# A change to a kernel

A Trainium2 kernel in Tile. Each change is traced through the code before it is run; then its result is given, and at the end why.

## The inputs

From the reference program:

~~~python
D_MODEL = 1024
BATCH = 1
SEQ = 256
DEPTH = 2
CTX_LEN = 256
GRID_W = 64
EPS = 1e-6
A_HEADS = 4
A_QK = 128
A_V = 256
A_WIDTH = A_HEADS * A_V
A_CHUNK = 64
F_BIAS_LO = 3.0
F_BIAS_HI = 6.0
B_HEADS = 8
B_QK = 64
B_V = 128
B_WIDTH = B_HEADS * B_V
B_QBLOCK = 128
ROPE_AXIS_DIM = B_QK // 2
ROPE_THETA = 10000.0
C_GROUPS = 4
C_GROUP_DIM = 256
C_WIDTH = C_GROUPS * C_GROUP_DIM
N_BRANCH = 3
COL_SIZES = (
    A_HEADS * A_QK, A_HEADS * A_QK, A_WIDTH, 4 * A_HEADS, A_WIDTH, A_WIDTH,
    B_HEADS * 2 * B_QK, B_HEADS * 2 * B_QK, B_WIDTH, B_WIDTH,
    C_WIDTH, C_WIDTH,
    N_BRANCH * D_MODEL,
)
D_IN = 2 * A_HEADS * A_QK + 3 * A_WIDTH + 4 * A_HEADS + 4 * B_HEADS * B_QK + 2 * B_WIDTH + 2 * C_WIDTH + N_BRANCH * D_MODEL
kernel_name = "hybrid_mlstm_diffattn_fourier_prefix_block"
_drawn_inputs = setup_inputs
def setup_inputs(seed: int = 0) -> dict:
    key = jax.random.key(seed)
    ks = jax.random.split(key, 24)
    f32 = jnp.float32
    nrm = lambda k, shape, s: jax.random.normal(k, shape, f32) * s
    f_base = jnp.linspace(F_BIAS_LO, F_BIAS_HI, A_HEADS, dtype=f32)
    zeros_h = jnp.zeros((A_HEADS,), f32)
    b_if = jnp.concatenate([zeros_h, f_base, zeros_h, f_base])[None, :] + nrm(ks[8], (DEPTH, 4 * A_HEADS), 0.1)
    return {
        "x": nrm(ks[0], (BATCH, SEQ, D_MODEL), 1.0),
        "c": nrm(ks[1], (BATCH, D_MODEL), 1.0),
        "ctx": nrm(ks[2], (BATCH, CTX_LEN, D_MODEL), 1.0),
        "c_ctx": nrm(ks[3], (D_MODEL,), 1.0),
        "norm_w": 1.0 + nrm(ks[4], (DEPTH, D_MODEL), 0.02),
        "w_ada": nrm(ks[5], (DEPTH, D_MODEL, 3 * D_MODEL), 0.5 * D_MODEL ** -0.5),
        "b_ada": nrm(ks[6], (DEPTH, 3 * D_MODEL), 0.02),
        "w_in": nrm(ks[7], (DEPTH, D_MODEL, D_IN), D_MODEL ** -0.5),
        "b_if": b_if,
        "a_norm_w": 1.0 + nrm(ks[9], (DEPTH, A_WIDTH), 0.02),
        "q_norm_w": 1.0 + nrm(ks[10], (DEPTH, B_QK), 0.02),
        "k_norm_w": 1.0 + nrm(ks[11], (DEPTH, B_QK), 0.02),
        "lambda_q1": nrm(ks[12], (DEPTH, B_QK), 0.1),
        "lambda_k1": nrm(ks[13], (DEPTH, B_QK), 0.1),
        "lambda_q2": nrm(ks[14], (DEPTH, B_QK), 0.1),
        "lambda_k2": nrm(ks[15], (DEPTH, B_QK), 0.1),
        "subln_w": 1.0 + nrm(ks[16], (DEPTH, B_V), 0.02),
        "w_a_out": nrm(ks[17], (DEPTH, A_WIDTH, D_MODEL), A_WIDTH ** -0.5),
        "w_b_out": nrm(ks[18], (DEPTH, B_WIDTH, D_MODEL), B_WIDTH ** -0.5),
        "w_c_out": nrm(ks[19], (DEPTH, C_WIDTH, D_MODEL), C_WIDTH ** -0.5),
        "w_out": nrm(ks[20], (DEPTH, D_MODEL, D_MODEL), D_MODEL ** -0.5),
    }
def setup_inputs(seed=0):
    import zlib
    import numpy as np
    out = dict(_drawn_inputs(seed))
    spreads = {}
    factors = {'norm_w': 8.0,
     'b_ada': 2.995,
     'a_norm_w': 8.0,
     'q_norm_w': 8.0,
     'k_norm_w': 8.0,
     'lambda_q1': 8.0,
     'lambda_k1': 6.671,
     'lambda_q2': 6.597,
     'lambda_k2': 8.0,
     'subln_w': 8.0}
    for name, (base, spread) in spreads.items():
        noise = np.random.default_rng([zlib.crc32(name.encode()), seed]).standard_normal(out[name].shape)
        drawn = base * np.exp(spread * noise) if base else spread * noise
        out[name] = jnp.asarray(drawn.astype(out[name].dtype))
    for name, factor in factors.items():
        out[name] = (out[name] * factor).astype(out[name].dtype)
    return out
~~~

## The kernel

This version passes the check below. Parts that the changes do not touch are left out, as marked.

~~~python
import math
from contextlib import ExitStack
import numpy as np
import concourse.bass as bass
import concourse.tile as tile
from concourse import mybir
from concourse._compat import with_exitstack
F32 = mybir.dt.float32
F32R = mybir.dt.float32r
ACTF = mybir.ActivationFunctionType
ALU = mybir.AluOpType
AX = mybir.AxisListType
# ... lines 13 to 16 left out
DEPTH = 2
# ... lines 18 to 22 left out
MAINB = 3
SIDEB = 5
RAWB = 4
WB = 3
ACTIVE = 5
LAG = 3
BACKLOG0 = 1500.0
BACKLOG1 = 1500.0
BACKLOGW = 4000.0
SEM_NS = 60.0
# ... lines 33 to 42 stand in the diff
GATE_HEAD = (1, 0)
S_ORDER = ((0, 1, 2, 3), (1, 0, 3, 2))
def a_parts(d, stream):
    o = S_ORDER[d]
    if stream == 0:
        return [(o[0], 0, 256, 0), (o[1], 128 * o[1], 128, 256)]
    return [(o[0], 256, 256, 0), (o[1], 256, 256, 256), (o[2], 256, 256, 512), (o[3], 128 * o[3], 128, 768)]
def shape_constants():
# ... lines 51 to 59 left out
    row = np.repeat(np.arange(rows, dtype=np.float32), 64)
    col = np.tile(np.arange(64, dtype=np.float32), rows)
    inv = (np.float32(10000.0) ** (-np.arange(0, 32, 2, dtype=np.float32) / np.float32(32))).astype(np.float32)
# ... lines 63 to 74 left out
    for g in range(4):
        for j in range(2):
            first[32 * g + j, 130 + j] = 1.0
            misc[32 * g + j, 256 + 128 * j:256 + 128 * (j + 1)] = 0.5
    return {"k_dft1": dft1, "k_dft2": dft2, "k_rope": rope, "k_first": first, "k_misc": misc}
class Clocks:
# ... lines 81 to 86 stand in the diff
            e, at = self.wrote.get(n, (engine, 0.0))
            if e != engine:
                start = max(start, at)
        for n in outs:
            for e, at in self.read.get(n, {}).items():
                if e != engine:
                    start = max(start, at)
        self.t[engine] = end = start + cost
        for n in ins:
            self.read.setdefault(n, {})[engine] = end + SEM_NS
# ... lines 97 to 102 stand in the diff
        if len(r) > bufs:
            self.read[name] = {"": self.last(r[-1 - bufs])}
    def last(self, n):
        return max([self.wrote.get(n, ("", 0.0))[1]] + list(self.read.get(n, {}).values()))
class Paced:
    def __init__(self, engine, clocks, key):
        self.engine, self.clocks, self.key = engine, clocks, key
# ... lines 110 to 115 stand in the diff
            if "out" not in k:
                outs.append(a[0])
            ins = [v for v in tiles if all(v is not o for o in outs)]
            size = [int(np.prod(v.shape[1:])) for v in tiles]
            n = max(size)
            on, rn = [o.name for o in outs], [v.name for v in ins if v.name not in ("hTh", "hTl")]
            c = self.clocks
            if name == "dma_start":
                at = c.book(self.key, [], rn, 1040 if self.key == "pool" else 60, 0)
                q = self.key + " queue"
                c.t[q] = max([at, c.t.get(q, 0.0)] + [c.last(o) for o in on]) + 4 * n * outs[0].shape[0] / 290
                for o in on:
                    c.wrote[o] = ("dma", c.t[q] + 2000)
            elif self.key == "dve":
                pointers = any(z == 1 for z in size) and n > 1
                c.book("dve", on, rn, 68 + 60 * pointers + (2.1 if "scan" in name else 1.042) * n, 95)
            elif self.key == "act":
                psum = any(v.name[:2] in ("ps", "pm") for v in ins)
                c.book("act", on, rn, (52 if psum else 93) + 0.833 * n, 125)
            else:
                c.book("pool", on, rn, 300 + (165 if "tensor_tensor" in name else 1) * n, 100)
# ... lines 137 to 139 left out
def hybrid_kernel(ctx: ExitStack, tc: tile.TileContext, t):
    nc = tc.nc
    x_in, ctx_in, out = t["x"], t["ctx"], t["out"]
    est = Clocks()
    clocks = est.t
    vector, scalar = Paced(nc.vector, est, "dve"), Paced(nc.scalar, est, "act")
    gpsimd, sync = Paced(nc.gpsimd, est, "pool"), Paced(nc.sync, est, "sync")
    const = ctx.enter_context(tc.tile_pool(name="const", bufs=1))
    wp = ctx.enter_context(tc.tile_pool(name="wp", bufs=1))
    gp = ctx.enter_context(tc.tile_pool(name="gp", bufs=1))
    sp = ctx.enter_context(tc.tile_pool(name="sp", bufs=1))
    pp = ctx.enter_context(tc.tile_pool(name="pp", bufs=1, space=PSUM))
    dp = ctx.enter_context(tc.tile_pool(name="dp", bufs=1, space=DRAM))
    ctx.enter_context(tc.manual_schedule())
    def after(ns):
        return clocks["pe"] + ns
# ... lines 156 to 162 stand in the diff
        uid[0] += 1
        return f"{s}_{uid[0]}"
    def ctile(shape, dt, tag):
        return const.tile(shape, dt, tag=tag, name=nm(tag))
    def gen(shape, dt, name):
        return gp.tile(shape, dt, tag="g", name=nm(name), bufs=NGEN)
    def gen_pair(shape, name):
        if 8 * int(np.prod(shape[1:])) <= 4128:
            p = gen([shape[0], 2] + shape[1:], F32R, name)
            return p[:, 0], p[:, 1]
        return gen(shape, F32R, name), gen(shape, F32R, name)
# ... lines 174 to 203 stand in the diff
        vector.transpose(out=b.rearrange("p b g j -> p g b j"), in_=src.rearrange("p g (i b) -> p g b i", b=4))
        d = dp.tile([128, 128 * groups], F32, tag="flip", name=nm("flip"), bufs=FLIPB)
        gpsimd.dma_start(out=d, in_=b.rearrange("p b g j -> p (b g j)"))
        return d
    def flip_in(d, r):
        gpsimd.dma_start(out=r.rearrange("p (a n) -> p a n", a=4), in_=d.rearrange("(a i) (b n) -> (i b) a n", a=4, b=4))
    def flip(src, name):
        r = gen([128, 128 * src.shape[1]], F32, name)
        d = flip_out(src, r)
# ... lines 213 to 216 left out
    def split_turned(r, T):
        split(r.rearrange("p (a g j) -> p g a j", a=4, j=32), *(T[:, z].rearrange("p (g a j) -> p g a j", a=4, j=32)
                                                              for z in range(2)))
    def gated(T, G):
        t4 = T.rearrange("p (a i h j) -> p h i a j", a=4, h=2, j=32)
        for h in range(2):
            g = G[:, h, :].rearrange("p (i a j) -> p i a j", a=4, j=32)
# ... lines 224 to 226 left out
    def load_x(i):
        xt[i] = gen([128, 1024], F32, "xt")
        src = ctx_in if i < 2 else x_in
        r0 = 128 * (i % 2)
        sync.dma_start(out=xt[i], in_=src[0, r0:r0 + 128, :])
# ... lines 232 to 238 left out
    mask = misc[:, 0:256].rearrange("p (d b) -> p d b", d=2)
# ... lines 240 to 245 left out
    def load_dft():
# ... lines 247 to 252 left out
        split(a, d1[:, 0], d1[:, 1])
        yield 0
        d2 = gen([128, 2, 512], F32R, "dft2")
        split(b, d2[:, 0], d2[:, 1])
# ... lines 257 to 273 left out
    scalar.activation(out=th, in_=ccol, func=ACTF.Tanh, scale=0.5)
    th2 = ctile([128, 16], F32, "th2")
    vector.scalar_tensor_tensor(th2, th, 1.0, ccol, op0=ALU.add, op1=ALU.mult)
    for j in range(2):
        vector.tensor_scalar(sct[:, :, j:j + 1], th2[:, 8 * j:8 * j + 8].unsqueeze(2), 0.5, None, op0=ALU.mult)
# ... lines 279 to 282 left out
    lam_init = [0.8 - 0.6 * math.exp(-0.3 * l) for l in range(DEPTH)]
    def param_cols():
        ps = ps_side()
# ... lines 286 to 293 left out
        gpsimd.tensor_tensor(ss, ss, chalf.to_broadcast(shape), op=ALU.pow)
# ... lines 295 to 298 left out
        for src, dst in ((0, 0), (1, 64), (2, 32), (3, 96)):
# ... lines 300 to 344 left out
    def ada_mm(raws, brow, dst):
        ps = ps_side()
# ... lines 347 to 349 left out
        vector.tensor_tensor(dst, ps, brow, op=ALU.add)
# ... lines 351 to 355 left out
    def ada_finish(l, pc, ks=slice(0, 8)):
        if l not in abt:
            abt[l] = small([128, 2, 8, 2], "ab", 2)
        ab = abt[l]
        pv = pc.rearrange("p (w k j) -> p w k j", w=2, j=2)
        nw = nwcol[:, l, ks].unsqueeze(2)
        vector.tensor_copy(ab[:, 1, ks], pv[:, 0])
        vector.scalar_tensor_tensor(ab[:, 0, ks], pv[:, 1], 1.0, nw.to_broadcast([128, nw.shape[1], 2]),
                                       op0=ALU.add, op1=ALU.mult)
    def ada_gen(l, pieces):
        acc = small([128, 32], "adac", 1)
# ... lines 367 to 389 left out
    def gate_bc(l, c0, stm):
        gb = small([128, 256], "gb", 2)
        ps = ps_side()
        mm(ps[:, 0:256], selb[:, stm, :], grow[l][:, c0:c0 + 256], True, True)
        scalar.copy(gb, ps[:, 0:256])
# ... lines 395 to 397 left out
    def norm_stats(tiles):
        outs, sums = [], []
        for x_ in tiles:
            outs.append(gen([128, 1024], F32, "junk"))
            sums.append(small([128, 1], "nss", 4))
            scalar.activation(out=outs[-1], in_=x_, func=ACTF.Square, accum_out=sums[-1])
            rstd_of(sums[-1], D, [128, 1])
        for x_, o, ss in zip(tiles, outs, sums):
            vector.tensor_scalar(o, x_, ss, None, op0=ALU.mult)
        return outs
    def norm_apply(l, i, src, base):
# ... lines 409 to 411 left out
        for k in range(4):
            kk = base + k
            if k < 2:
                scalar.activation(out=tmp[:, k, :], in_=src[:, k, :], func=ACTF.Identity,
                                     scale=ab[:, 0, kk, st:st + 1], bias=ab[:, 1, kk, st:st + 1])
            else:
                vector.tensor_scalar(tmp[:, k, :], src[:, k, :], ab[:, 0, kk, st:st + 1], ab[:, 1, kk, st:st + 1],
                                        op0=ALU.mult, op1=ALU.add)
        hi = hTh[:, base:base + 4, 128 * i:128 * i + 128]
        scalar.copy(hi, tmp)
        return lambda: vector.tensor_tensor(hTl[:, base:base + 4, 128 * i:128 * i + 128], tmp, f32(hi),
                                               op=ALU.subtract)
    def transpose_half(xs, b):
        ps = ps_side()
        v = ps.rearrange("p (k n) -> p k n", k=4)
        for k in range(4):
            transpose(v[:, k, :], xs[:, 128 * (4 * b + k):128 * (4 * b + k + 1)], ident)
        return v
    plan = []
# ... lines 431 to 436 stand in the diff
        c = 0
        for s, n in srcs:
            if form == "rows":
                for g in range(2):
                    sync.dma_start(out=r[:, 2 * g:2 * g + 2, c:c + n],
                                   in_=s[512 * p + 256 * g:512 * p + 256 * g + 256, :].rearrange("(p u) f -> p u f", u=2))
            else:
                sync.dma_start(out=r[:, :, c:c + n], in_=s[512 * p:512 * (p + 1), :].rearrange("(k p) f -> p k f", p=128))
            c += n
        made[i] = r[:, :, 0:c]
# ... lines 447 to 452 stand in the diff
        est.rotate("wl", WB, lo.name)
        h, lo = h[:, :, 0:n], lo[:, :, 0:n]
        made[i] = (h, lo)
        if plan[i][2] == "cols":
            r = r.rearrange("p k (f u) -> p k u f", u=2)
            h, lo = (v.rearrange("p k (u f) -> p k u f", u=2) for v in (h, lo))
        split(r, h, lo)
    limit = [0]
    def split_to(n):
        while emitted["split"] < n:
            emit_split(emitted["split"])
            emitted["split"] += 1
        limit[0] = n
    def prefetch(i, held):
        end = min(len(plan), limit[0])
        while emitted["split"] < min(i + WB - held, end):
            while emitted["raw"] < min(emitted["split"] + RAWB, end):
                emit_raw(emitted["raw"])
                emitted["raw"] += 1
            emit_split(emitted["split"])
            emitted["split"] += 1
    cursor = [0]
    def next_piece(held=0):
        i = cursor[0]
        cursor[0] += 1
        prefetch(i, held)
        return made.pop(i)
    def wcols(w, *cols, form=None):
        srcs = [(w[:, c:c + n], n) for c, n in cols]
        plan.append((0, srcs, form))
        plan.append((1, srcs, form))
    def three(o, a, b, first, last):
# ... lines 485 to 487 left out
        mm(o, al, bh, False, last)
    def hslice(kt, t0, n):
        return hTh[:, kt, t0:t0 + n], hTl[:, kt, t0:t0 + n]
    def fm_chunk(rhs, evac, ntok, bank=ps_main, step=4):
# ... lines 492 to 499 left out
        for p in range(2):
            wh, wl = next_piece()
            for k0, u in [(a, b) for a in range(0, 4, step) for b in range(2)]:
                if outs[u] is None:
                    outs[u] = bank()[:, 0:ntok[u]]
                for k in range(k0, k0 + step):
                    three(outs[u], (wh[:, k, 128 * u:128 * u + 128], wl[:, k, 128 * u:128 * u + 128]),
# ... lines 507 to 514 left out
    def tm_chunk(lhs, tiles, evac, single=False, step=4):
        n = 1 if single else 2
        pairs = [tiles[i:i + n] for i in range(0, len(tiles), n)]
# ... lines 518 to 520 left out
        if single:
            w = {p: next_piece(p) for p in range(2)}
            todo.sort(key=lambda q: q[1])
        for p, a, k0 in todo:
            if p not in w:
                w[p] = next_piece()
            wh, wl = w[p]
            pr = pairs[a]
            if outs[a] is None:
                m = wh.shape[2]
                outs[a] = ps_main()[:, 0:m * max(n, 512 // m)].rearrange("p (t f) -> p t f", f=m)
            for b, i in enumerate(pr):
                for k in range(k0, k0 + step):
                    three(outs[a][:, b, :], lhs(4 * p + k, i), (wh[:, k, :], wl[:, k, :]),
# ... lines 535 to 574 left out
    def layer(l, P):
        last = l == DEPTH - 1
        T0 = 256 if last else 0
        NTOK = 512 - T0
        TILES = [2, 3] if last else [0, 1, 2, 3]
        NTL = len(TILES)
        w_in = t["w_in"][l]
        ST = {}
        def packed(name, i):
            if NTOK == 512:
                return gen([128, 2, NTOK], F32, name)
            if i % 2 == 0:
                ST["half", name] = gen([128, 4, NTOK], F32, name)
            return ST["half", name][:, 2 * (i % 2):2 * (i % 2) + 2, :]
        def tail(s, key, g, src):
            T = yield from flip(src, key + "T")
            yield from gated(T, s["G"])
            ST[key][g] = s["G"]
        def gates_side():
# ... lines 594 to 598 left out
            vector.tensor_scalar(pre, ps, P["bcol"], None, op0=ALU.add)
            e = gen([128, 512], F32, "lse")
            f = pre[64:128, :]
            scalar.activation(out=e[64:128, :], in_=f, func=ACTF.Abs)
            scalar.activation(out=e[64:128, :], in_=e[64:128, :], func=ACTF.Exp, scale=-1.0)
            scalar.activation(out=e[64:128, :], in_=e[64:128, :], func=ACTF.Ln, bias=1.0)
            lm = gen([64, 2, 512], F32, "lfm")
            lf, m = lm[:, 0, :], lm[:, 1, :]
            vector.scalar_tensor_tensor(lf, f, 0.0, e[64:128, :], op0=ALU.min, op1=ALU.subtract)
# ... lines 608 to 611 left out
            scan(m[F, :], lf[F, :], ig[F, :], 0.0, op0=ALU.add, op1=ALU.max)
            yield 0
            scan(m[B, rev_c], lf[B, rev_c], ig[B, rev_c], 0.0, op0=ALU.add, op1=ALU.max)
            scan(m[B, rev_x], lf[B, rev_x], ig[B, rev_x], m[B, 0:1], op0=ALU.add, op1=ALU.max)
            Rc, Rx = gen([64, 384], F32, "Rc"), gen([64, 896], F32, "Rx")
            at = gen([64, 512], F32, "at")
            def cum(p, rev, o, src, init):
                n = src.shape[-1]
                if rev:
                    o, src = o[:, ::-1], src[:, ::-1]
                scan(o, cones[p, :].to_broadcast([32, n]), src, init, op0=ALU.mult, op1=ALU.add)
            for p, d in ((F, 0), (B, 1)):
                pc = {q[0]: q for q in a_parts(d, 0)}
                for st, t0, n, o in a_parts(d, 1):
# ... lines 626 to 636 left out
                    vector.tensor_tensor(at[p, 128 * st:128 * st + 128], ig[p, 128 * st:128 * st + 128], own,
                                            op=ALU.subtract)
                for z, Rz in ((0, Rc), (1, Rx)):
                    for st, t0, n, o in a_parts(d, z):
                        vector.tensor_tensor(Rz[p, o:o + n], Rz[p, o:o + n], m[p, t0:t0 + n], op=ALU.subtract)
            dR = dp.tile([8, 1280], F32, tag="dR", name=nm("dR"), bufs=2)
            for z in range(2):
                if not last:
# ... lines 645 to 647 left out
            yield when(at, m)
            acol = small([128, 4, 2, 4], "acol", 1)
            ecol = small([128, 4, 2, 4], "ecol", 1)
            for src, dst, ex in ((at, acol, False), (m, ecol, True)):
                ps = ps_side()
                v = ps[:, 0:256].rearrange("p (i c) -> p i c", c=64)
                for i in range(4):
                    transpose(v[:, i, :], src[:, 128 * i:128 * i + 128], ident[0:64, 0:64])
                v = v.rearrange("p i (d c) -> p i d c", d=2)[:, :, :, 0:4]
                if ex:
                    scalar.activation(out=dst, in_=v, func=ACTF.Exp, scale=-1.0)
                else:
                    vector.tensor_scalar(dst, v, -1.0, None, op0=ALU.mult)
            ST["acol"], ST["ecol"] = acol, ecol
        def a_proj(h):
            s = {}
            def oz():
                G = packed("Ga", h)
                to = gen([128, 2, NTOK], F32, "to")
                def evo(u, ps):
                    scalar.activation(out=to[:, u, :], in_=ps, func=ACTF.Tanh, scale=0.5)
# ... lines 669 to 676 stand in the diff
                yield from oz()
                drain(normers)
            vh = gen([128, 4, 258], F32R, "vh")
            vl = gen([128, 4, 258], F32R, "vl")
            s["v"] = (vh, vl)
            scalar.copy(vh[:, :, 256:258], ones_pair.unsqueeze(1).to_broadcast([128, 4, 2]))
            scalar.copy(vl[:, :, 256:258], zero4[:, 0:2].unsqueeze(1).to_broadcast([128, 4, 2]))
            def evv(a, pr, ps):
                n = len(pr)
                split(ps[:, 0:n, 0:256], vh[:, pr[0]:pr[0] + n, 0:256], vl[:, pr[0]:pr[0] + n, 0:256])
                if gates:
                    scalar.copy(gpad[:, pr[0], :].rearrange("p (b a x) -> p a b x", a=2, b=2)[:, :, :, 0:4],
# ... lines 689 to 696 left out
            def ev(u, ps):
                if u == 0:
                    split(ps, qkh[:, 0, 0:NTOK], qkl[:, 0, 0:NTOK])
                else:
                    split(ps, qkh[:, 1, :], qkl[:, 1, :], scale=128.0 ** -0.5)
            def rhs(u, kt):
                return hslice(kt, T0, NTOK) if u == 0 else hslice(kt, 0, 512)
            todo.append(fm_chunk(rhs, ev, (NTOK, 512), *((ps_side, 2) if start else ())))
            if start:
                for q in range(4):
                    more = quarter(q + 1) if q < 3 else iter(())
                    for g, n, then in START:
                        for _ in range(n):
                            next(todo[g])
                        if then:
                            next(more, None)
# ... lines 713 to 718 left out
            if "G" not in s:
                yield from oz()
        def a_side(h):
            s = ST["a", h]
            (qkh, qkl), (vh, vl) = s["qk"], s["v"]
            while "acol" not in ST:
                yield after(1000)
            acol, ecol, dR = ST["acol"], ST["ecol"], ST["dR"]
            def load_R(z, d):
                Rt = gen([128, 896], F32, "Rb")
                o, n = (0, 384) if z == 0 else (384, 896)
                gpsimd.dma_start(out=Rt[:, 0:n], in_=dR[4 * d + h:4 * d + h + 1, o:o + n].to_broadcast([128, n]))
                return Rt
            units = [(z, d) for z in ((1,) if last else (0, 1)) for d in range(2)]
            Rn = {0: load_R(*units[0])}
            if last:
                St = gen([128, 4, NTOK], F32, "S")
                S = [St[:, j, :] for j in range(4)]
            else:
                St = [gen([128, 2, NTOK], F32, "S") for _ in range(2)]
                S = [St[j // 2][:, j % 2, :] for j in range(4)]
            Sd = gen([128, 4, 2, 128], F32, "Sd")
            for j in range(4):
# ... lines 742 to 752 stand in the diff
            def weigh(ui):
                z, d = units[ui]
                parts = a_parts(d, z)
                n = (384, 896)[z]
                R = Rn.pop(ui)
                if ui + 1 < len(units):
                    Rn[ui + 1] = load_R(*units[ui + 1])
                for st, t0, w, o in parts:
                    scalar.activation(out=R[:, o:o + w], in_=R[:, o:o + w], func=ACTF.Relu, scale=-1.0,
                                         bias=acol[:, st, d, h:h + 1])
                yield 0
                scalar.activation(out=R[:, 0:n], in_=R[:, 0:n], func=ACTF.Exp, scale=-1.0)
                where = {}
                for st, t0, w, o in parts:
# ... lines 767 to 769 left out
                    for c0, c1 in zip(cuts, cuts[1:]):
                        src = Sd[:, st, d, :] if c0 == 128 * st else S[st][:, c0 - T0:c1 - T0]
                        r = R[:, o + c0 - t0:o + c1 - t0]
                        vector.tensor_tensor(r, r, src, op=ALU.mult)
                        yield 0
                Ah, Al = gen([128, 896], F32R, "Ah"), gen([128, 896], F32R, "Al")
                split(R[:, 0:n], Ah[:, 0:n], Al[:, 0:n])
                return Ah, Al, where, when(Ah, Al)
            def weighted_sum(ui, Ah, Al, where, i):
                z, d = units[ui]
                ps = ps_side()
                ss = [q[0] for q in a_parts(d, z) if (q[0], i) in where]
                for q, st in enumerate(ss):
# ... lines 783 to 796 stand in the diff
                if ui + 1 < len(units):
                    nxt = yield from weigh(ui + 1)
                yield now[3]
                for i in (2 * units[ui][0], 2 * units[ui][0] + 1):
                    weighted_sum(ui, *now[:3], i)
                    yield when()
            hs = small([128, 4], "hs", 4)
            junk = small([128, 256], "junk", 1)
            for i in TILES:
                scalar.activation(out=junk, in_=H[:, i, :], func=ACTF.Square, accum_out=hs[:, i:i + 1])
            i0 = TILES[0]
            yield rstd_of(hs[:, i0:4], 256, [128, NTL])
            for i in TILES:
                vector.tensor_scalar(H[:, i, :], H[:, i, :], hs[:, i:i + 1], None, op0=ALU.mult)
            while "G" not in s:
                yield after(1000)
            yield when(H)
            if FLIP_H:
                s["tail"] = launch(tail(s, "ya", h, H[:, i0:4, :].rearrange("p i (h f) -> p (i h) f", h=2)), True)
                return
            for dh in range(0 if FLIP_H else 2):
                ps = ps_side()
                for q, i in enumerate(TILES):
                    transpose(ps[:, 128 * q:128 * q + 128], H[:, i, 128 * dh:128 * dh + 128], ident)
                g = s["G"][:, dh, :]
                b = 8 * l + 2 * h + dh
                vector.scalar_tensor_tensor(g, ps[:, 0:NTOK], awcol[:, b:b + 1], g, op0=ALU.mult, op1=ALU.mult)
                yield when()
            ST["ya"][h] = s["G"]
        def b_proj(g):
            s = {}
            if last:
# ... lines 829 to 833 left out
            def evq(a, pr, ps):
                scalar.copy(Q[:, 2 * a:2 * a + 2, :], ps)
            def evk(a, pr, ps):
                scalar.copy(K[:, 2 * a:2 * a + 2, :], ps)
            yield from tm_chunk(hlhs, TILES, evq)
            yield from tm_chunk(hlhs, [0, 1, 2, 3], evk)
            vt = [gen([128, 4, 256], F32R, "vt") for _ in range(2)]
            def evv(a, pr, ps):
                for hd in range(2):
                    split(ps[:, :, 128 * hd:128 * hd + 128], vt[hd][:, 2 * a:2 * a + 2, 0:128],
                          vt[hd][:, 2 * a:2 * a + 2, 128:256])
            yield from tm_chunk(hlhs, [0, 1, 2, 3], evv)
            s["Q"], s["K"], s["v"] = Q, K, vt
            ST["b", g] = s
            s["rec"] = launch(b_side(g))
# ... lines 849 to 855 stand in the diff
            wb, cw, sw = wts
            if has_ctx:
                v = X[:, 0:2, :].rearrange("p t (s f) -> p (t s) f", f=64)
                vector.tensor_tensor(v, v, wb.unsqueeze(1).to_broadcast([128, 8, 64]), op=ALU.mult)
            x0 = nt - 2
            yield 0
            tmp = gen([128, 2, 256], F32, "rtmp")
            for tt in range(2):
# ... lines 864 to 866 left out
                for hh in range(2):
                    vector.tensor_tensor(tv[:, :, :, hh, :], xv[:, :, :, 1 - hh, :],
                                            sv[:, :, hh, :].unsqueeze(1).to_broadcast([128, 4, 2, 16]), op=ALU.mult)
                yield 0
                c = X[:, x0 + tt, :].rearrange("p (s f) -> p s f", f=64)
                vector.tensor_tensor(c, c, cw[:, tt, :].unsqueeze(1).to_broadcast([128, 4, 64]), op=ALU.mult)
                yield 0
            vector.tensor_tensor(X[:, x0:nt, :], X[:, x0:nt, :], tmp, op=ALU.add)
        def b_side(g):
# ... lines 876 to 880 left out
            st = small([128, 32], "bst", 4)
            qs = st[:, 0:nq]
            ks = st[:, 16:32]
            for X, n, ss in ((K, 4, ks), (Q, NTL, qs)):
                sq = gen([128, n, 256], F32, "sq")
                scalar.activation(out=sq, in_=X, func=ACTF.Square)
                yield 0
                vector.tensor_reduce(ss, sq.rearrange("p t (s f) -> p (t s) f", f=64), axis=AX.X, op=ALU.add)
                at = rstd_of(ss, 64, [128, 4 * n])
                yield 0
            yield at
            kv = K.rearrange("p t (s f) -> p (t s) f", f=64)
            vector.tensor_tensor(kv, kv, ks.unsqueeze(2).to_broadcast([128, 16, 64]), op=ALU.mult)
            qsc = small([128, 2, 16], "qsc", 4)
# ... lines 895 to 898 left out
            yield from rope(Q, NTL, P["q"], not last)
            yield when(K, Q)
            def qk_load(hd):
                (dk, dq), b = flips[hd]
                flip_in(dk, b[:, 0:512])
                flip_in(dq, b[:, 512:512 + NTOK])
                return b
            flips, loads = [], {}
            if FLIP_K:
                for hd in range(2):
                    b = gen([128, 1024], F32, "qkf")
                    c = slice(128 * hd, 128 * hd + 128)
                    flips.append(((flip_out(K[:, :, c], b[:, 0:512]), flip_out(Q[:, :, c], b[:, 512:512 + NTOK])), b))
                yield when(*flips[0][0])
                loads[0] = qk_load(0)
            def qk_transpose(X, nt, n, name):
                T = gen([128, 2, n], F32R, name)
                if FLIP_K:
                    o = 512 * (name == "qT")
                    split_turned(loads[hd][:, o:o + n], T)
                    return T
                ps = ps_side()
                for i in range(nt):
                    transpose(ps[:, 128 * i:128 * i + 128], X[:, i, 128 * hd:128 * hd + 128], ident)
                split(ps[:, 0:n], T[:, 0, :], T[:, 1, :])
                return T
            O = (s["O"] if last else gen([128, NTL, 256], F32, "O")).rearrange("p t (h f) -> p t h f", h=2)
            os_ = small([128, NTL * 2], "os", 4)
            def softmax(hd, i, p2, n):
                c0 = 4 * i + 2 * hd
                mx = small([128, 2], "mx", 4)
# ... lines 930 to 934 left out
                ll = small([128, 2], "ll", 4)
                for m_ in range(2):
                    scalar.activation(out=Pt[:, m_, 0:n], in_=p2[m_][:, 0:n], func=ACTF.Exp,
                                         scale=qsc[:, 0, c0 + m_:c0 + m_ + 1], bias=mx[:, m_:m_ + 1],
                                         accum_out=ll[:, m_:m_ + 1])
                scoring[0] = False
                yield when(ll, Pt, banks=0)
                ri = small([128, 2], "ri", 8)
                vector.reciprocal(ri, ll)
                vector.scalar_tensor_tensor(ri[:, 1:2], ri[:, 1:2], ll[:, 0:1], P["nlam"], op0=ALU.mult, op1=ALU.mult)
                vector.scalar_tensor_tensor(Pt[:, 0, 0:n], Pt[:, 1, 0:n], ri[:, 1:2], Pt[:, 0, 0:n],
                                               op0=ALU.mult, op1=ALU.add)
                if FLIP_W:
                    return (flip_out(Pt[:, 0, 0:n].rearrange("p (g f) -> p g f", f=128), Pt[:, 1, 0:n]), Pt), ri, 0
                return Pt, ri, when(Pt)
            def w_transpose(Pt, n):
                W = gen([128, 2, 512], F32R, "W")
                if FLIP_W:
# ... lines 953 to 957 left out
                split(ps[:, 0:n], W[:, 0, 0:n], W[:, 1, 0:n])
                return W
            def pv(hd, i, W, n, r):
                ps = ps_side()
                nk = n // 128
                for k in range(nk):
                    for z, m in ((0, 256), (1, 128)):
# ... lines 965 to 974 stand in the diff
                cur = None
                if it is not None and it[1] == 0:
                    hd = it[0]
                    if FLIP_K:
                        yield when(loads[hd])
                    kT = qk_transpose(K, 4, 512, "kT")
                    yield 0
                    qT = qk_transpose(Q, NTL, NTOK, "qT")
                    at_qk = when(qT, kT, banks=2)
                if len(pend) == LAG or it is None and pend:
                    cur = pend.pop(0)
# ... lines 986 to 988 left out
                if it is not None:
                    hd, i = it
                    n = 256 if TILES[i] < 2 else 512
                    yield at_qk
                    while scoring[0]:
# ... lines 994 to 1001 left out
                    Pt, ri, at = yield from softmax(hd, i, p2, n)
                    pend.append([hd, i, Pt, at, n, ri[:, 0:1]])
                    if FLIP_K and (hd, i) == (0, NTL - 2):
                        loads[1] = qk_load(1)
                for p in pend[:-1] if it is not None else pend:
                    if FLIP_W and not p[3]:
# ... lines 1008 to 1011 left out
                if cur is not None:
# ... lines 1013 to 1015 left out
            yield rstd_of(os_, 128, [128, NTL * 2])
            ov = O.rearrange("p t h f -> p (t h) f")
            vector.tensor_tensor(ov, ov, os_.unsqueeze(2).to_broadcast([128, NTL * 2, 128]), op=ALU.mult)
            while "G" not in s:
                yield after(1000)
            yield when(O)
            if FLIP_O:
                s["tail"] = launch(tail(s, "yb", g, ov), True)
                return
            for hd in range(0 if FLIP_O else 2):
                ps = ps_side()
                for i in range(NTL):
                    transpose(ps[:, 128 * i:128 * i + 128], O[:, i, hd, :], ident)
                gg = s["G"][:, hd, :]
                vector.scalar_tensor_tensor(gg, ps[:, 0:NTOK], slcol[:, l:l + 1], gg, op0=ALU.mult, op1=ALU.mult)
                yield when()
            ST["yb"][g] = s["G"]
        def c_proj(g):
            s = {}
            Uh, Ul = gen_pair([128, NTL, 256], "U")
            def evu(a, pr, ps):
                F = gen([128, 2, 384], F32, "fold")
                scalar.copy(F[:, :, 256:384], ps[:, :, 128:256])
                for c, op in ((0, ALU.add), (128, ALU.subtract)):
                    vector.tensor_tensor(F[:, :, c:c + 128], ps[:, :, 0:128], F[:, :, 256:384], op=op)
                split(F[:, :, 0:256], Uh[:, 2 * a:2 * a + 2, :], Ul[:, 2 * a:2 * a + 2, :])
            yield from tm_chunk(hlhs, TILES, evu)
            s["U"] = (Uh, Ul)
            ST["c", g] = s
            s["rec"] = launch(c_side(g))
# ... lines 1046 to 1052 stand in the diff
            s = ST["c", g]
            Uh, Ul = s["U"]
            if "dft" not in ST:
                ST["dft"] = yield from load_dft()
            dft1h, dft1l, dft2h, dft2l = ST["dft"]
            yield when(Uh, Ul)
            ns = NTL // 2
            mw = 129 if ns == 2 else 130
            Th, Tl = gen_pair([128, 2, 2, ns, mw], "T")
            if mw > 129:
                for T in (Th, Tl):
                    scalar.copy(T[:, :, :, 0, 129], zero4[:, 0:4].rearrange("p (a b) -> p a b", a=2))
            for dh in range(2):
                for q in range(ns):
                    ps = ps_side()
                    for k in range(2):
                        c = slice(128 * dh, 128 * dh + 128)
# ... lines 1070 to 1076 stand in the diff
            yield when(Th, Tl, banks=2)
            for eh in range(2):
                pq = []
                for cs in range(2):
                    ps = ps_side()
                    c = slice(256 * cs + 128 * eh, 256 * cs + 128 * eh + 128)
                    three(ps[:, 0:mw * ns], (dft2h[:, c], dft2l[:, c]),
                          (Th[:, eh, cs].rearrange("p s m -> p (s m)"), Tl[:, eh, cs].rearrange("p s m -> p (s m)")),
                          True, True)
                    pq.append(ps[:, 0:mw * ns].rearrange("p (s m) -> p s m", s=ns)[:, :, 0:129])
                YQ = gen([128, ns, 386], F32, "YQ")
                Y, Qs = YQ[:, :, 0:256], YQ[:, :, 256:385]
                scalar.copy(Qs, pq[1])
                vector.tensor_tensor(Y[:, :, 0:129], pq[0], Qs, op=ALU.subtract)
                vector.tensor_tensor(Y[:, :, 255:128:-1], pq[0][:, :, 1:128], Qs[:, :, 1:128], op=ALU.add)
                gg = s["G"][:, eh, :].rearrange("p (s m) -> p s m", s=ns)
                vector.tensor_tensor(gg, Y, gg, op=ALU.mult)
                yield when(banks=2)
            ST["yc"][g] = s["G"]
        yacc = {}
        def merge(states, ahead, key, first, final):
            ys = {}
            def split_y(q):
                yh, yl = ys[q] = gen_pair([128, 2, NTOK], "y")
                y = ST[key].pop(q)
                if key == "ya" and FLIP_H:
                    for u in range(2):
                        b = 8 * l + 2 * q + u
                        split(y[:, u, :], yh[:, u, :], yl[:, u, :], scale=awcol[:, b:b + 1])
                elif key == "yb" and FLIP_O:
                    split(y, yh, yl, scale=slcol[:, l:l + 1])
                else:
                    split(y, yh, yl)
            def spread(g, every):
                for n, _ in enumerate(g):
                    q = len(ys)
                    if q < 4 and q in ST[key] and n % every == 0:
                        split_y(q)
                    yield
            def gate(dd):
                tt = packed("mt", dd)
                tts[dd] = tt
                def evm(u, ps):
                    scalar.activation(out=tt[:, u, :], in_=ps, func=ACTF.Tanh, scale=0.5)
                yield from spread(fm_chunk(hrhs(T0, NTOK), evm, NTOK), 3)
# ... lines 1122 to 1126 left out
            for dd in range(4):
                if not ahead:
                    yield from gate(dd)
                tt = tts.pop(dd)
                if first:
                    yacc[dd] = packed("yacc", dd)
                if final:
                    yfin[dd] = gen_pair([128, 2, NTOK], "yf")
                def evz(u, ps, tt=tt, dd=dd):
                    if first:
                        vector.scalar_tensor_tensor(yacc[dd][:, u, :], tt[:, u, :], 1.0, ps, op0=ALU.add, op1=ALU.mult)
                        return
                    vector.scalar_tensor_tensor(tt[:, u, :], tt[:, u, :], 1.0, ps, op0=ALU.add, op1=ALU.mult)
                    vector.tensor_tensor(yacc[dd][:, u, :], yacc[dd][:, u, :], tt[:, u, :], op=ALU.add)
                    if final:
                        split(yacc[dd][:, u, :], yfin[dd][0][:, u, :], yfin[dd][1][:, u, :])
                def rhs(u, kt):
                    while len(ys) <= kt // 2:
# ... lines 1145 to 1147 left out
                yield from spread(fm_chunk(rhs, evz, NTOK), 1)
# ... lines 1149 to 1151 left out
        def w_out_main(after):
            def lhs(kt, i):
                yh, yl = yfin[kt // 2]
                c = 128 * i - T0
                return yh[:, kt % 2, c:c + 128], yl[:, kt % 2, c:c + 128]
            if not last:
                for i in TILES:
                    xn[i] = gen([128, 1024], F32, "xn")
            for stm, cc in [(a, b) for a in ((1,) if last else (1, 0)) for b in range(4)]:
# ... lines 1161 to 1255 left out
        ps = ps_side()
# ... lines 1257 to 1299 left out
    def do(L, l, kind, i):
        ST = L["ST"]
# ... lines 1302 to 1368 left out
~~~

## The check

Each version is built for the chip and then run in the instruction-level simulator with its race detector on. The run must end, and the outputs must be finite and agree with the reference within bounds. A version can fail by a data race, a semaphore race, a deadlock, NaN or inf, wrong values, a read of memory that it has not written, or a refusal by the build. The simulator fills memory that was never written with NaN and refuses most reads of bytes that still belong to an earlier tile. Tile gives a tile its slot at its first write; tiles of one tag take their slots in the order in which the code first writes them, while other ready work may be reordered; a deadlock over slots is found when the kernel is built.

## Change 1, to the kernel above

~~~diff
--- before.py
+++ after.py
@@ -33,10 +33,10 @@
 READY_NS = 400.0
 SIDE_NS = 500.0
 ORDER0 = "A0 A1 A2 A3 B0 C0 C1 B1 C2 C3 B2 M0 B3 M2 M1 W0"
-ORDER1 = "A0 B0 A1 B1 A2 A3 C0 B2 B3 M0 C1 C2 C3 M1 M2 W0"
-FLIP_H, FLIP_O, FLIP_K, FLIP_W = True,True,False,False
+ORDER1 = "A0 B0 A1 B1 A2 A3 C0 B2 B3 M0 C1 C2 C3 M2 M1 W0"
+FLIP_H, FLIP_O, FLIP_K, FLIP_W = True, True, True, True
 FLIPB = 12
-AHEAD = ((0, 1, 1), (1, 1, 0))
+AHEAD = ((0, 1, 1), (1, 1, 1))
 TURN0 = (1, 0)
 START = ((0, 4, 1), (0, 4, 1), (1, 2, 0), (1, 2, 0))
 GATES = 16
@@ -81,6 +81,33 @@
     def __init__(self):
         self.t = {"pe": 0.0, "dve": 0.0, "act": 0.0, "pool": 0.0, "sync": 0.0}
         self.wrote, self.read, self.ring = {}, {}, {}
+        self.held = []
+    def later(self, due, tiles, fn):
+        names = {v.name for v in tiles}
+        for n in names:
+            self.read.setdefault(n, {})["later"] = due + 1200
+        self.held.append((due, names, fn))
+    def emit_held(self, chosen):
+        pick, names = [], set()
+        for q in reversed(self.held):
+            if q in chosen or q[1] & names:
+                pick.insert(0, q)
+                names |= q[1]
+        for q in pick:
+            self.held.remove(q)
+        for q in pick:
+            for n in q[1]:
+                self.read.get(n, {}).pop("later", None)
+            q[2]()
+    def settle(self, names):
+        chosen = [q for q in self.held if q[1] & names]
+        if chosen:
+            self.emit_held(chosen)
+    def elapse(self):
+        now = max(self.t["pe"], self.t["dve"])
+        chosen = [q for q in self.held if q[0] <= now]
+        if chosen:
+            self.emit_held(chosen)
     def book(self, engine, outs, ins, cost, tail):
         start = self.t[engine]
         for n in outs + ins:
@@ -97,6 +124,10 @@
         for n in outs:
             self.wrote[n] = (engine, end + tail + SEM_NS)
         return end
+    def clear(self, tag, bufs):
+        r = self.ring.get(tag, [])
+        if len(r) >= bufs:
+            self.settle({r[-bufs]})
     def rotate(self, tag, bufs, name):
         r = self.ring.setdefault(tag, [])
         r.append(name)
@@ -110,6 +141,9 @@
     def __getattr__(self, name):
         f = getattr(self.engine, name)
         def call(*a, **k):
+            if self.key == "dve":
+                self.clocks.elapse()
+            self.clocks.settle({v.name for v in list(a) + list(k.values()) if hasattr(v, "shape") and hasattr(v, "name")})
             args = list(a) + list(k.values())
             tiles = [v for v in args if hasattr(v, "shape") and hasattr(v, "name")]
             outs = [k[o] for o in ("out", "accum_out") if o in k]
@@ -156,7 +190,9 @@
     def when(*tiles, banks=1):
         r = est.ring.get("ps", [])
         old = r[-SIDEB:][:banks] if len(r) >= SIDEB else []
-        return max([0.0] + [est.wrote[v.name][1] for v in tiles if v.name in est.wrote] + [est.last(n) for n in old]) + READY_NS
+        held = [est.read[v.name]["later"] for v in tiles if "later" in est.read.get(v.name, {})]
+        return max([0.0] + held + [est.wrote[v.name][1] for v in tiles if v.name in est.wrote] +
+                   [est.last(n) for n in old]) + READY_NS
     uid = [0]
     normers = []
     def nm(s):
@@ -174,30 +210,41 @@
     def small(shape, tag, bufs=2, dt=F32):
         return sp.tile(shape, dt, tag=tag, name=nm(tag), bufs=bufs)
     def ps_main():
+        est.clear("pm", MAINB)
         b = pp.tile([128, 512], F32, tag="pm", name=nm("pm"), bufs=MAINB)
         est.rotate("pm", MAINB, b.name)
         return b
     def ps_side():
+        est.clear("ps", SIDEB)
         b = pp.tile([128, 512], F32, tag="ps", name=nm("ps"), bufs=SIDEB)
         est.rotate("ps", SIDEB, b.name)
         return b
     def f32(ap):
         return ap.bitcast(F32)
     def mm(o, a, b, start, stop):
+        est.elapse()
+        est.settle({o.name, a.name, b.name})
         n = int(np.prod(b.shape[1:]))
         ins = [v.name for v in (a, b) if v.name not in ("hTh", "hTl")]
-        est.book("pe", [o.name], ins, max(n * 0.4167 + 2.5, 27) * (4 if b.dtype == F32 else 1) / (128 // o.shape[0]), 160)
+        est.book("pe", [o.name], ins, max((n * 0.4453 + 4) * (4 if b.dtype == F32 else 1), 105) * o.shape[0] / 128 * a.shape[0] / 128, 160)
         nc.tensor.matmul(out=o, lhsT=a, rhs=b, start=start, stop=stop)
     def transpose(o, a, idn):
-        est.book("pe", [o.name], [a.name], 112, 160)
+        est.elapse()
+        est.settle({o.name, a.name})
+        est.book("pe", [o.name], [a.name], 109, 160)
         nc.tensor.transpose(o, a, idn)
+    def ready(*tiles):
+        return max(est.wrote.get(v.name, ("", 0.0))[1] for v in tiles)
+    def later(src, tiles, fn):
+        est.later(ready(src), (src,) + tuple(tiles), fn)
     def split(src, hi, lo, scale=None):
         if scale is None:
             scalar.copy(hi, src)
-            vector.tensor_tensor(lo, src, f32(hi), op=ALU.subtract)
+            later(hi, (src, lo), lambda: vector.tensor_tensor(lo, src, f32(hi), op=ALU.subtract))
         else:
             scalar.activation(out=hi, in_=src, func=ACTF.Copy, scale=scale)
-            vector.scalar_tensor_tensor(lo, src, scale, f32(hi), op0=ALU.mult, op1=ALU.subtract)
+            later(hi, (src, lo), lambda: vector.scalar_tensor_tensor(lo, src, scale, f32(hi), op0=ALU.mult,
+                                                                      op1=ALU.subtract))
     def flip_out(src, b):
         groups = src.shape[1]
         b = b.rearrange("p (b g j) -> p b g j", b=4, j=32)
@@ -431,6 +478,7 @@
     made = {}
     emitted = {"raw": 0, "split": 0}
     def emit_raw(i):
+        est.clear("raw", RAWB)
         r = wp.tile([128, 4, 256 + GATES], F32, tag="raw", name=nm("raw"), bufs=RAWB)
         est.rotate("raw", RAWB, r.name)
         p, srcs, form = plan[i]
@@ -447,6 +495,8 @@
     def emit_split(i):
         r = made[i]
         n = r.shape[2]
+        est.clear("wh", WB)
+        est.clear("wl", WB)
         h = wp.tile([128, 4, 256 + GATES], F32R, tag="wh", name=nm("wh"), bufs=WB)
         lo = wp.tile([128, 4, 256 + GATES], F32R, tag="wl", name=nm("wl"), bufs=WB)
         est.rotate("wh", WB, h.name)
@@ -669,8 +719,10 @@
                 yield from fm_chunk(hrhs(T0, NTOK), evo, NTOK)
                 def evz(u, ps):
                     scalar.activation(out=G[:, u, :], in_=ps, func=ACTF.Tanh, scale=0.5)
-                    vector.scalar_tensor_tensor(G[:, u, :], G[:, u, :], 1.0, ps, op0=ALU.add, op1=ALU.mult)
-                    vector.scalar_tensor_tensor(G[:, u, :], to[:, u, :], 1.0, G[:, u, :], op0=ALU.add, op1=ALU.mult)
+                    def finish():
+                        vector.scalar_tensor_tensor(G[:, u, :], G[:, u, :], 1.0, ps, op0=ALU.add, op1=ALU.mult)
+                        vector.scalar_tensor_tensor(G[:, u, :], to[:, u, :], 1.0, G[:, u, :], op0=ALU.add, op1=ALU.mult)
+                    later(G, (ps, to), finish)
                 yield from fm_chunk(hrhs(T0, NTOK), evz, NTOK)
                 s["G"] = G
             if l and h == 0:
@@ -742,11 +794,13 @@
                 ps = ps_side()
                 three(ps[:, 0:NTOK], (qkh[:, 1, 128 * j:128 * j + 128], qkl[:, 1, 128 * j:128 * j + 128]),
                       (qkh[:, 0, 0:NTOK], qkl[:, 0, 0:NTOK]), True, True)
-                scalar.copy(S[j], ps[:, 0:NTOK])
-                if j in TILES:
-                    c = 128 * j - T0
-                    vector.tensor_tensor(Sd[:, j], ps[:, c:c + 128].unsqueeze(1).to_broadcast([128, 2, 128]), mask,
-                                            op=ALU.mult)
+                def finish(j=j, ps=ps):
+                    scalar.copy(S[j], ps[:, 0:NTOK])
+                    if j in TILES:
+                        c = 128 * j - T0
+                        vector.tensor_tensor(Sd[:, j], ps[:, c:c + 128].unsqueeze(1).to_broadcast([128, 2, 128]), mask,
+                                                op=ALU.mult)
+                later(ps, (S[j], Sd), finish)
                 yield when()
             H = gen([128, 4, 256], F32, "H")
             rr = small([128, 2, 4, 1], "rr", 4)
@@ -783,14 +837,16 @@
                     o = where[st, i]
                     three(ps[:, 0:258], (Ah[:, o:o + 128], Al[:, o:o + 128]), (vh[:, st, :], vl[:, st, :]),
                           q == 0, q == len(ss) - 1)
-                r = rr[:, d, i, :]
-                vector.tensor_scalar(r, ps[:, 256:257], -1.0, ecol[:, i, d, h:h + 1], op0=ALU.mult, op1=ALU.max)
-                vector.tensor_tensor(r, r, ps[:, 256:257], op=ALU.max)
-                vector.reciprocal(r, r)
-                if d == 0:
-                    scalar.activation(out=H[:, i, :], in_=ps[:, 0:256], func=ACTF.Copy, scale=r)
-                else:
-                    vector.scalar_tensor_tensor(H[:, i, :], ps[:, 0:256], r, H[:, i, :], op0=ALU.mult, op1=ALU.add)
+                def finish():
+                    r = rr[:, d, i, :]
+                    vector.tensor_scalar(r, ps[:, 256:257], -1.0, ecol[:, i, d, h:h + 1], op0=ALU.mult, op1=ALU.max)
+                    vector.tensor_tensor(r, r, ps[:, 256:257], op=ALU.max)
+                    vector.reciprocal(r, r)
+                    if d == 0:
+                        later(r, (ps, H), lambda: scalar.activation(out=H[:, i, :], in_=ps[:, 0:256], func=ACTF.Copy, scale=r))
+                    else:
+                        vector.scalar_tensor_tensor(H[:, i, :], ps[:, 0:256], r, H[:, i, :], op0=ALU.mult, op1=ALU.add)
+                later(ps, (rr, H), finish)
             nxt = yield from weigh(0)
             for ui in range(len(units)):
                 now = nxt
@@ -849,7 +905,8 @@
             G = packed("Gb", g)
             def evz(u, ps):
                 scalar.activation(out=G[:, u, :], in_=ps, func=ACTF.Tanh, scale=0.5)
-                vector.scalar_tensor_tensor(G[:, u, :], G[:, u, :], 1.0, ps, op0=ALU.add, op1=ALU.mult)
+                later(G, (ps,), lambda: vector.scalar_tensor_tensor(G[:, u, :], G[:, u, :], 1.0, ps, op0=ALU.add,
+                                                                     op1=ALU.mult))
             yield from fm_chunk(hrhs(T0, NTOK), evz, NTOK)
             s["G"] = G
         def rope(X, nt, wts, has_ctx):
@@ -965,10 +1022,16 @@
                         mm(ps[:, 0:m], W[:, z, 128 * k:128 * k + 128], vt[hd][:, k, 0:m], k == 0 and z == 0,
                            k == nk - 1 and z == 1)
                 o = O[:, i, hd, :]
-                scalar.activation(out=o, in_=ps[:, 0:128], func=ACTF.Copy, scale=r)
-                vector.scalar_tensor_tensor(o, ps[:, 128:256], r, o, op0=ALU.mult, op1=ALU.add)
-                junk = small([128, 256], "junk", 1)[:, 0:128]
-                scalar.activation(out=junk, in_=o, func=ACTF.Square, accum_out=os_[:, 2 * i + hd:2 * i + hd + 1])
+                def finish():
+                    scalar.activation(out=o, in_=ps[:, 0:128], func=ACTF.Copy, scale=r)
+                    later(o, (ps, os_), more)
+                def more():
+                    vector.scalar_tensor_tensor(o, ps[:, 128:256], r, o, op0=ALU.mult, op1=ALU.add)
+                    later(o, (os_,), square)
+                def square():
+                    junk = small([128, 256], "junk", 1)[:, 0:128]
+                    scalar.activation(out=junk, in_=o, func=ACTF.Square, accum_out=os_[:, 2 * i + hd:2 * i + hd + 1])
+                later(ps, (o, os_), finish)
             items = [(hd, i) for hd in range(2) for i in range(NTL)]
             pend = []
             for it in items + [None] * LAG:
@@ -1046,7 +1109,8 @@
             G = packed("Gc", g)
             def evz(u, ps):
                 scalar.activation(out=G[:, u, :], in_=ps, func=ACTF.Tanh, scale=0.5)
-                vector.scalar_tensor_tensor(G[:, u, :], G[:, u, :], 1.0, ps, op0=ALU.add, op1=ALU.mult)
+                later(G, (ps,), lambda: vector.scalar_tensor_tensor(G[:, u, :], G[:, u, :], 1.0, ps, op0=ALU.add,
+                                                                     op1=ALU.mult))
             yield from fm_chunk(hrhs(T0, NTOK), evz, NTOK)
             s["G"] = G
         def c_side(g):
@@ -1070,7 +1134,8 @@
                         three(ps[:, 0:258], (Uh[:, 2 * q + k, c], Ul[:, 2 * q + k, c]), (dft1h[:, k, :], dft1l[:, k, :]),
                               k == 0, k == 1)
                     v = ps[:, 0:258].rearrange("p (c m) -> p c m", c=2)
-                    split(v, Th[:, dh, :, q, 0:129], Tl[:, dh, :, q, 0:129])
+                    o = Th[:, dh, :, q, 0:129], Tl[:, dh, :, q, 0:129]
+                    later(v, o, lambda v=v, o=o: split(v, *o))
                     yield when()
             while "G" not in s:
                 yield after(1000)
~~~

### Trace

1. Hunks in order.
 - Constants: `ORDER1` swaps M1 and M2, `FLIP_K` and `FLIP_W` go True, and `AHEAD` becomes `((0, 1, 1), (1, 1, 1))`.
 - `Clocks`: a list `held` with `later`, `emit_held`, `settle`, `elapse` and `clear`.
 - `Paced.call`: `elapse` for dve, then `settle` over all operand names.
 - `when`: adds the held times.
 - `ps_main`, `ps_side`, `emit_raw`, `emit_split`: `clear` before the tags pm, ps, raw, wh, wl.
 - `mm`, `transpose`: elapse, settle, new costs.
 - `split`: the low part is deferred.
 - `oz`, Gb, Gc: the gate products are deferred.
 - `a_side`: S/Sd and H evacuations are deferred. `pv`: a three-link chain. `c_side`: a deferred `split`.

2. Does `ORDER1` stay a valid order? M2 needs the C states. C0 to C3 all precede M2, and M1's B0 to B3 precede as well. Whether the first/final flags follow position or kind stands in lines left out of `do`. The printed `merge(states, ahead, key, first, final)` takes them as arguments.

3. `FLIP_K` True: `b = gen([128, 1024])`, and `flip_out` writes b[:, 0:512] for K and b[:, 512:512+NTOK] for Q. For the last layer NTOK = 256, with columns 512:768. `qk_load` refills the same ranges from DRAM. `qk_transpose` reads `o = 512 * (name == "qT")`, n = 512 or NTOK. Writes cover reads. `loads[1]` is filled at (0, NTL-2) and read at hd 1, i 0, which comes later. The DMA operands go through tiles, so Tile orders them.

4. `FLIP_W` True: the scratch is `Pt[:, 1, 0:n]`, whose last use as data is the preceding `scalar_tensor_tensor`. At n = 256, groups = 2 and the flip tile is [128, 256]. The refill is in lines left out.

5. Does a deferred read of a PSUM bank outlive its slot? `clear("ps", 5)` looks at `r[-5]`, the bank about to be replaced, and settles it before `pp.tile`. Single-link closures (`split`, `oz`, S, gates) are therefore issued before the new bank's first matmul. For MAINB = 3 the same holds with `r[-3]`.

6. Multi-link closures: `settle` runs `emit_held` once and does not loop. In `pv`, `finish` calls `later(o, (ps, os_), more)`, so a `clear` that finds `finish` would leave `more` holding the old bank. Can `finish` still be held five banks on? It is due at PE end + 160 + 60 ns. Most of the banks in between take several matmuls each at about 105 ns or more before scaling, and each `mm` calls `elapse`. So `finish` is out by then. If `more` is still held, `clear` issues it, and its successor `square` names no bank. The bank is safe.

7. H in `weighted_sum`: the d = 0 `finish` re-holds an activation naming (r, ps, H). The d = 1 `finish` writes H by `vector.scalar_tensor_tensor`, but its first operation, `vector.tensor_scalar` on r, already settles rr and so issues that activation at the latest. For i = 0, unit d = 0 precedes unit d = 1, in that order. The main read of H settles d = 1's `finish`, which has no further link. `rr[:, d, i, :]` is distinct per (d, i). H is closed by the settle inside `call`.

8. `c_side`: the outer closure names v, Th, Tl; its `split` re-holds the Tl write. If a matmul on Th meets the outer one, it is issued and Th is written; the matmul on Tl then settles the second link. Are Th and Tl one tile? ns = 2: 8·2·2·2·129 = 8256 bytes; ns = 1: 8·2·2·130 = 4160. Both exceed 4128, so they are two tiles. The first matmul of `three` is in a line left out; the printed last is (al, bh). `yield when(Th, Tl, banks=2)` also adds the held time plus 1200 ns.

9. `os_` in `b_side`: the chain is finish, more, square, and only `square` writes the column. `yield rstd_of(os_, ...)` settles names once. If the last `pv`'s `finish` or `more` is still held there, one link is issued and the column is read unwritten. What stands between? The lines after `if cur is not None:` are left out; a yield there would let other PE work pass. With PE moving about 1 µs and little ACT backlog, finish (220 ns), more (about 350 ns later) and square (about 350 ns later) all go out through `elapse`. With a longer ACT backlog they do not. The printed lines neither prove nor exclude this; it stays the most exposed read.

10. Late binding: the closures in `split`, `evz`, `pv` and `weighted_sum` capture call-local names. `a_side` binds `j=j, ps=ps`, and `c_side` binds `v=v, o=o`. In `pv`, `o` and `r` are locals. No capture shifts.

11. Can `emit_held` reorder dependents? It collects earlier entries that share names, in reverse, and keeps their order. A nested `elapse` could issue a younger entry before a still-unrun picked one, which needs both to share a name and fall due within one operation. The order-sensitive pairs (d = 0 and d = 1 on one H column) lie a whole unit apart.

12. `junk`, tag with one slot: `square` allocates and writes it in one go. In `a_side` the first activation settles H, which may issue a `square`; its junk is written before a_side's junk is first written. Later iterations find no held H entry, and scalar calls do not elapse. No interleaving inside a_side's junk.

13. Tag "g" has no `clear`. Deferral prolongs source tiles briefly, `AHEAD` keeps mt tiles (two half-packed pairs at NTOK 256) longer, and `FLIP_K` adds qkf tiles. NGEN and `do` are left out, so slot demand cannot be counted. Engines follow the emitted order, so a shortage would appear as a slot deadlock at build.

14. Operand legality: no new operand kinds. Each deferred DVE operation has at most one PSUM input, as the Trainium skill's page on PSUM requires: in `more`, ps and o (SBUF); in the Sd product, ps and mask. GpSimd gets no PSUM operand. Tile adds the semaphores and the bank ordering from the emitted order.

15. Weighing: every printed deferred access is issued before its reader by `settle`, save the three-link `os_` chain, which rests on estimated time. Slot demand on "g" is the second risk. Neither is shown to fail. The forecast is a narrow pass. The riskiest access is the read of `os_` in `rstd_of`, covered by `elapse` in `mm` and by the settle in `call` only if earlier links have gone out.

Verdict before the run: it passes the check (chance of passing: 57 in 100).

### Result

The version read memory that it had not written, or went out of bounds.

~~~text
RuntimeError: Attempt to read data for sbuf tensor os_1100_7194 (id: 783) accessed memory that's partially uninitialized
~~~

## Trying a fix

Step 9 found this: os_1100_7194 is an `os_` tile, partially uninitialized because `settle` issued one link of the `pv` chain and left `square` held when `rstd_of(os_, ...)` read it. Looping in `settle` finishes every chain, including those of H, Tl and the PSUM banks.

~~~diff
--- before.py
+++ after.py
@@ -102,6 +102,7 @@
     def settle(self, names):
         chosen = [q for q in self.held if q[1] & names]
-        if chosen:
+        while chosen:
             self.emit_held(chosen)
+            chosen = [q for q in self.held if q[1] & names]
     def elapse(self):
         now = max(self.t["pe"], self.t["dve"])
~~~

All three links name `os_`, so the loop runs `finish`, `more` and `square` before the reader is emitted. Each link leaves `held` before it runs and the chains are finite, so the loop ends. Links now go out somewhat earlier, which can change slot timing on tag "g"; a nested settle may also issue a younger entry first, on other columns. The failed run seems to have got past the build, so a pass is likely. Chance of passing: 84 in 100.

The patched version passed the check.

The pass confirms that `os_` is now filled before its read; it does not show which link had been held. The patch cures the fault (not run on a chip) and gives up only the deferral of a later link past an operation that names one of its tiles, or past the reuse of its bank. The body of `rstd_of` is left out; that its read of `os_` goes through `settle` rests on the pass. "left `square` held": if `finish` was held, `more` was left. "on other columns": `settle` matches tile names, not columns. "finishes every chain": the loop stops once no held entry names a settled tile, so a `clear` of a bank can still leave `square` held, which names no bank. Settling `os_` repeatedly at `rstd_of` would mend only this reader.

## Why change 1 failed

The rule comes from the code: a reader must be emitted after the link of a held chain that writes its tile, and so after every link that leads to that write. Before the change, `pv` emitted its three operations outright, in order, so each column was written before `rstd_of` was reached. On a chip the fault would remain: the emitted program itself reads the column before it is written, and semaphores derived from that order cannot restore it.

The trace in hindsight. Step 9 named the place and the mechanism, then let estimated times weigh against it. The estimate only chooses when to emit; nothing printed forces three links out before the read. `elapse` runs in `mm`, in `transpose` and in `call` for dve, and issues only what is already due, with the older entries that share a tile name with it. With one-shot `settle`, correctness depended on clock movement between the last `pv` and `rstd_of`, so step 15 should not have forecast a pass.

Step 6 rests on the same estimate for `finish`; its bank claim is not shown to have failed. Step 9's "about 350 ns later" is right for `more` (52 + 0.833 · 128 + 125 + 60, about 344 ns) but low for `square`: 68 + 60 + 1.042 · 128 + 95 + 60 is about 416 ns.

Step 11 saw that a nested `elapse` can issue a younger entry ahead of picked entries that have not yet run. Its condition that both "fall due within one operation" is too narrow: `settle` chooses by name alone, so a nested `settle` can issue a younger entry first whether or not it is due. The patched version leaves both open, and its pass shows no damage from them in this run. The second risk, slots of tag "g", did not come about: the patched version built and passed with the same tiles.

To carry over. Where emission is deferred through closures that themselves defer more work, check that the flush before a read or an overwrite of a tile goes on until no link that must come before it is still held or still to be deferred. An estimated clock that usually empties the chain does not order the final write before the read.
